# A change to a kernel

A Trainium2 kernel in Tile. Each change is traced through the code before it is run; then its result is given, and at the end why.

## The inputs

From the reference program:

~~~python
D_MODEL = 1024
BATCH = 1
SEQ = 4096
DEPTH = 1
D_HYENA = 768
D_LRU = 768
D_MIX = D_HYENA + D_LRU
N_HYENA_GROUPS = 12
N_LRU_HEADS = 12
LRU_HEAD_DIM = D_LRU // N_LRU_HEADS
D_IN = 4 * D_HYENA + 2 * D_LRU
HYENA_SHORT_CONV = 3
LRU_CONV = 4
FILTER_EMB_DIM = 33
FILTER_BANDS = (FILTER_EMB_DIM - 1) // 2
FILTER_HIDDEN = 64
FILTER_TARGET = 1e-2
FAST_DECAY_PCT = 0.3
SLOW_DECAY_PCT = 1.5
MIN_DECAY = math.log(FILTER_TARGET) / FAST_DECAY_PCT
MAX_DECAY = math.log(FILTER_TARGET) / SLOW_DECAY_PCT
LRU_C = 8.0
EPS = 1e-6
kernel_name = "hymba_hyena_rglru_bidir_block"
_drawn_inputs = setup_inputs
def setup_inputs(seed: int = 0) -> dict:
    key = jax.random.key(seed)
    ks = iter(jax.random.split(key, 40))
    f32 = jnp.float32
    def nrm(shape, scale):
        return jax.random.normal(next(ks), shape, f32) * scale
    x = jax.random.normal(next(ks), (BATCH, SEQ, D_MODEL), f32)
    a_c = jax.random.uniform(next(ks), (DEPTH, 2, D_LRU), f32, 0.9, 0.999)
    a_base = a_c ** (1.0 / LRU_C)
    lru_lam = jnp.log(a_base) - jnp.log1p(-a_base)
    return {
        "x": x,
        "norm_g": 1.0 + nrm((DEPTH, D_MODEL), 0.02),
        "w_in": nrm((DEPTH, D_MODEL, D_IN), D_MODEL ** -0.5),
        "hy_conv_w": nrm((DEPTH, HYENA_SHORT_CONV, 3 * D_HYENA), HYENA_SHORT_CONV ** -0.5),
        "hy_conv_b": nrm((DEPTH, 3 * D_HYENA), 0.02),
        "flt_w1": nrm((DEPTH, FILTER_EMB_DIM, FILTER_HIDDEN), FILTER_EMB_DIM ** -0.5),
        "flt_b1": nrm((DEPTH, FILTER_HIDDEN), 0.02),
        "flt_f1": 1.0 + nrm((DEPTH, FILTER_HIDDEN), 0.02),
        "flt_w2": nrm((DEPTH, FILTER_HIDDEN, FILTER_HIDDEN), FILTER_HIDDEN ** -0.5),
        "flt_b2": nrm((DEPTH, FILTER_HIDDEN), 0.02),
        "flt_f2": 1.0 + nrm((DEPTH, FILTER_HIDDEN), 0.02),
        "flt_w3": nrm((DEPTH, FILTER_HIDDEN, FILTER_HIDDEN), FILTER_HIDDEN ** -0.5),
        "flt_b3": nrm((DEPTH, FILTER_HIDDEN), 0.02),
        "flt_f3": 1.0 + nrm((DEPTH, FILTER_HIDDEN), 0.02),
        "flt_w4": nrm((DEPTH, FILTER_HIDDEN, 2 * D_HYENA), FILTER_HIDDEN ** -0.5),
        "hy_skip": nrm((DEPTH, D_HYENA), 0.5),
        "lru_conv_w": nrm((DEPTH, LRU_CONV, D_LRU), LRU_CONV ** -0.5),
        "lru_conv_b": nrm((DEPTH, D_LRU), 0.02),
        "lru_wa": nrm((DEPTH, 2, N_LRU_HEADS, LRU_HEAD_DIM, LRU_HEAD_DIM), LRU_HEAD_DIM ** -0.5),
        "lru_ba": nrm((DEPTH, 2, D_LRU), 0.02),
        "lru_wx": nrm((DEPTH, 2, N_LRU_HEADS, LRU_HEAD_DIM, LRU_HEAD_DIM), LRU_HEAD_DIM ** -0.5),
        "lru_bx": nrm((DEPTH, 2, D_LRU), 0.02),
        "lru_lam": lru_lam,
        "hy_out_g": 1.0 + nrm((DEPTH, D_HYENA), 0.02),
        "lru_out_g": 1.0 + nrm((DEPTH, D_LRU), 0.02),
        "w_out": nrm((DEPTH, D_MIX, D_MODEL), D_MIX ** -0.5),
        "final_g": 1.0 + nrm((D_MODEL,), 0.02),
    }
def setup_inputs(seed=0):
    import zlib
    import numpy as np
    out = dict(_drawn_inputs(seed))
    spreads = {}
    factors = {'norm_g': 3.19,
     'hy_conv_b': 4.44,
     'flt_b1': 8.0,
     'flt_f1': 8.0,
     'flt_b2': 8.0,
     'flt_f2': 8.0,
     'flt_b3': 8.0,
     'flt_f3': 64.0,
     'lru_ba': 25.488,
     'lru_bx': 23.331,
     'hy_out_g': 35.928,
     'lru_out_g': 33.237,
     'final_g': 7.85}
    for name, (base, spread) in spreads.items():
        noise = np.random.default_rng([zlib.crc32(name.encode()), seed]).standard_normal(out[name].shape)
        drawn = base * np.exp(spread * noise) if base else spread * noise
        out[name] = __import__('jax').numpy.asarray(drawn.astype(out[name].dtype))
    for name, factor in factors.items():
        out[name] = (out[name] * factor).astype(out[name].dtype)
    return out
~~~

## The kernel

This version passes the check below. Parts that the changes do not touch are left out, as marked.

~~~python
import itertools
import math
from contextlib import ExitStack
import numpy as np
import concourse.bass as bass
import concourse.tile as tile
from concourse import mybir
from concourse.masks import make_identity
from concourse._compat import with_exitstack
F32 = mybir.dt.float32
F32R = mybir.dt.float32r
AF = mybir.ActivationFunctionType
ALU = mybir.AluOpType
PSUM = bass.MemoryType.PSUM
DRAM = bass.MemoryType.DRAM
P = 128
L = 4096
D = 1024
C = 768
CB = C // P
KT = D // P
TC = 512
KH = 2
NR = 3
NE = 3
NO = 8
LEAD = 3
NCH = L // TC
NX = 9
S1 = 1.0
S2 = 1.0
X1 = 10
X2 = 16
S3 = 1.6
WU = 0.5
WM = 0.27
WI = 2.2
AHEAD = 3
EPS = 1e-6
TWO_PI = 2.0 * math.pi
# ... lines 41 to 43 left out
MAGIC = 1.5 * 2.0 ** 23
PI_LO = 3.1415925
def shape_constants():
# ... lines 47 to 49 left out
    bands = np.linspace(1e-4, 15, 16, dtype=f)
    ang = (w[:, None] * bands[None, :]).astype(f).astype(np.float64)
    z = np.concatenate([t[:, None], np.cos(ang), -np.sin(ang)], 1).astype(f)
    zf = np.zeros((P, L), f)
    zf[:33] = z.T
    zf[64:97, 1:] = z[:0:-1].T
    tn = np.zeros((P, 64), f)
    tn[:64] = -t.reshape(64, 64)
    trev = np.ones(L, f)
    trev[1:] = t[:0:-1]
    tn[64:] = -trev.reshape(64, 64)
    lo, hi = math.log(1e-2) / 0.3, math.log(1e-2) / 1.5
    absd = np.abs(np.linspace(lo, hi, C, dtype=f))[None, :]
    pp = np.arange(128)[:, None].astype(np.float64)
    k1 = np.arange(64)[None, :].astype(np.float64)
    fa = np.zeros((128, 128))
# ... lines 66 to 69 left out
    tb = np.zeros((128, 65, 128))
    ib = np.zeros((128, 65, 128))
    for k in range(65):
        th = TWO_PI * ((j[:, None] * (k + 128 * j[None, :])) % 8192) / 8192
        c, s = np.cos(th), np.sin(th)
        if k == 0 or k == 64:
            r = 0 if k == 0 else 64
            tb[r:r + 64, k, :64] = c
            tb[r:r + 64, k, 64:] = -s
        else:
            tb[:64, k, :64] = c
            tb[:64, k, 64:] = -s
            tb[64:, k, :64] = s
            tb[64:, k, 64:] = c
        wre = np.concatenate([c.T, s.T], 1)
        wim = np.concatenate([-s.T, c.T], 1)
# ... lines 86 to 88 left out
        if k == 64:
            wre = np.concatenate([np.zeros((64, 64)), c.T], 1)
            wim = np.concatenate([np.zeros((64, 64)), -s.T], 1)
        ib[:64, k], ib[64:, k] = wre, wim
    p64 = np.arange(64)[None, :].astype(np.float64)
    kk = np.arange(64)[:, None].astype(np.float64)
    fi = np.zeros((128, 64))
    fi[:64] = 2 * np.cos(TWO_PI * kk * p64 / 128) / 8192
    fi[0] = 1.0 / 8192
    fi[64:] = -2 * np.sin(TWO_PI * kk * p64 / 128) / 8192
    fi[64] = np.cos(math.pi * p64[0]) / 8192
    return dict(c_zf=zf, c_tn=tn, c_absd=absd.astype(f), c_fa=fa.astype(f), c_tb=tb.astype(f),
                c_ib=ib.astype(f), c_fi=fi.astype(f))
@with_exitstack
def tile_hymba_block(ctx: ExitStack, tc: tile.TileContext, a: dict, out: bass.AP, dbg=None):
    nc = tc.nc
    dram = ctx.enter_context(tc.tile_pool(name="dram", bufs=1, space=DRAM))
    cst = ctx.enter_context(tc.tile_pool(name="cst", bufs=1))
    xs = [[dram.tile([P, KH, TC], F32, name=f"xs{n}_{h}") for h in range(KT // KH)] for n in range(NCH)]
    xb_d = [dram.tile([P, L], F32, name=f"xbd{b}") for b in range(CB)]
    ut_d = dram.tile([L, C], F32, name="utd")
    x0_d = [dram.tile([P, L], F32, name=f"x0d{b}") for b in range(CB)]
    yt_d = dram.tile([L, C], F32, name="ytd")
    yl_d = [dram.tile([P, L], F32, name=f"yld{b}") for b in range(CB)]
    yf_d = [dram.tile([P, L], F32, name=f"yfd{b}") for b in range(CB)]
    s_d = [dram.tile([2, CB, P, TC], F32, name=f"sd{n}") for n in range(NCH)]
    ef_d = dram.tile([2, 64, 64, C], F32, name="efd")
    eu_d = dram.tile([2, 64, 64, C], F32, name="eud")
    ey_d = dram.tile([2, 64, 64, C], F32, name="eyd")
    ident = cst.tile([P, P], F32, name="ident")
    make_identity(nc, ident)
    identr = cst.tile([P, P], F32R, name="identr")
    nc.vector.tensor_copy(identr, ident)
    def flip(dst, src):
        nc.tensor.transpose(dst.bitcast(F32R), src, identr)
    ones = cst.tile([P, 1], F32, name="ones")
    nc.vector.memset(ones, 1.0)
    epsb = cst.tile([P, 1], F32, name="epsb")
    nc.vector.memset(epsb, EPS)
    rn = cst.tile([P, CB], F32, name="rn")
    main = ctx.enter_context(tc.tile_pool(name="main", bufs=1))
    psm = ctx.enter_context(tc.tile_pool(name="psm", bufs=1, space=PSUM))
    psctx = ExitStack()
    pcfg = dict(pool=psctx.enter_context(tc.tile_pool(name="psa", bufs=1, space=PSUM)), aux=2, hi=0)
    right = ExitStack()
    xpool = right.enter_context(tc.tile_pool(name="xpool", bufs=1, side="right"))
    NW = 8
    def mm_ps():
        return psm.tile([P, TC], F32, name="mm", bufs=2)
    def aux_ps():
        return pcfg["pool"].tile([P, 2, 512], F32, name="aux", bufs=pcfg["aux"])
# ... lines 140 to 149 left out
    def load_params(gi, eng):
        rows = xpool.tile([P, KT, P], F32, name="s4", bufs=2)[:, 0, :]
        nc.vector.memset(rows, 0.0)
        cols = cst.tile([P, P], F32, name=f"cols{gi}")
        r0 = 0
        for name, src, n in groups[gi]:
# ... lines 156 to 160 left out
        ps = aux_ps()[:, 0, 0:P]
        nc.tensor.transpose(ps, rows, ident)
        nc.vector.tensor_copy(cols, ps)
    def prm(name, i):
        t, c0 = par[name]
        return t[:, c0 + i:c0 + i + 1]
    half_b = cst.tile([P, 24], F32, name="half_b")
    sp4 = cst.tile([P, 12], F32, name="sp4")
    nsp4 = cst.tile([P, 12], F32, name="nsp4")
    fb = cst.tile([P, 3], F32, name="fb")
    def derived_params():
# ... lines 172 to 174 left out
        t = lambda n: cst.tile([P, 12], F32, name="sp_" + n)
# ... lines 176 to 195 left out
    x0w = cst.tile([P, 24], F32, name="x0w")
    def scale_x0_conv():
        hcw, c0 = par["hcw"]
        for k in range(3):
            nc.vector.tensor_tensor(x0w[:, 6 * k:6 * k + 6], hcw[:, c0 + 18 * k + 6:c0 + 18 * k + 12], rn, ALU.mult)
        hcb, c0 = par["hcb"]
        nc.vector.tensor_tensor(x0w[:, 18:24], hcb[:, c0 + 6:c0 + 12], rn, ALU.mult)
    halo = cst.tile([P, 24, 3], F32, name="halo")
    nc.gpsimd.memset(halo, 0.0)
    def split_x(raw):
        x = xpool.tile([P, 2, TC], F32R, name="x", bufs=NX)
        if pcfg["hi"] == 0:
            nc.gpsimd.tensor_copy(x[:, 0], raw)
        else:
            nc.scalar.activation(x[:, 0], raw, AF.Copy)
        nc.vector.tensor_tensor(x[:, 1], raw, x[:, 0].bitcast(F32), ALU.subtract)
        return x
    def phase_x():
        tiles = []
        with tc.tile_pool(name="xp", bufs=1, side="right") as xp:
            for n in range(NCH):
                xt = [xp.tile([P, D], F32, name="xt", bufs=4) for _ in range(4)]
                ss = xp.tile([P, 2, 4], F32, name="ss", bufs=2)
                for q in range(4):
                    t0 = n * TC + q * P
                    nc.sync.dma_start(xt[q], a["x"][0, t0:t0 + P, :])
                    for h in range(2):
                        sq = pcfg["pool"].tile([P, TC], F32, name="xt", bufs=1)
                        nc.scalar.activation(sq, xt[q][:, h * TC:(h + 1) * TC], AF.Square, accum_out=ss[:, h, q:q + 1])
                rt = xp.tile([P, 4], F32, name="rt", bufs=2)
# ... lines 226 to 228 left out
                for q in range(4):
                    nc.vector.tensor_scalar(xt[q], xt[q], rt[:, q:q + 1], None, op0=ALU.mult)
                chunk = []
                for kt in range(KT):
                    ps = pcfg["pool"].tile([P, TC], F32, name="xt", bufs=1)
                    for q in range(4):
                        nc.tensor.transpose(ps[:, q * P:(q + 1) * P], xt[q][:, kt * P:(kt + 1) * P], ident)
                    g = prm("ng", kt)
                    if kt % KH == 0:
                        raw = xpool.tile([P, KH, TC], F32, name="xraw", bufs=NR)
                    nc.scalar.activation(raw[:, kt % KH], ps, AF.Copy, scale=g)
                    chunk.append(split_x(raw[:, kt % KH]))
                    if kt % KH == KH - 1:
                        nc.sync.dma_start(xs[n][kt // KH], raw)
                yield chunk
    def load_x(n):
        chunk = []
        for h in range(KT // KH):
            raw = xpool.tile([P, KH, TC], F32, name="xraw", bufs=NR)
            nc.sync.dma_start(raw, xs[n][h])
            chunk += [split_x(raw[:, i]) for i in range(KH)]
        return chunk
    def load_w(e, i):
        stg = xpool.tile([P, KT, P], F32, name="s4", bufs=2)
        nc.sync.dma_start(stg, a["w_in"][0][:, e * P:(e + 1) * P].rearrange("(k p) e -> p k e", p=P))
        if i >= NW and "wx" not in pcfg:
            pcfg["wx"] = right.enter_context(tc.tile_pool(name="wx", bufs=1, side="right"))
        w = main.tile([P, 2, KT, P], F32R, name="w", bufs=NW) if i < NW else \
            pcfg["wx"].tile([P, 2, KT, P], F32R, name="w", bufs=2)
        nc.vector.tensor_copy(w[:, 0], stg)
        nc.vector.tensor_tensor(w[:, 1], stg, w[:, 0].bitcast(F32), ALU.subtract)
        return w
    def inproj(passes, chunks):
        nxt = next(chunks)
        wt = [load_w(e, i) for i, e in enumerate(passes[0])]
        for pi, es in enumerate(passes):
            after = passes[pi + 1] if pi + 1 < len(passes) else []
            wn = []
            for n in range(NCH):
                x = nxt
                for i, (e, w) in enumerate(zip(es, wt)):
                    if i == AHEAD and n + 1 < NCH:
                        nxt = next(chunks) if pi == 0 else load_x(n + 1)
                    if i == AHEAD and n + 1 == NCH and after:
                        nxt = load_x(0)
                    ps = mm_ps()
                    for kt in range(KT):
                        nc.tensor.matmul(ps, lhsT=w[:, 0, kt, :], rhs=x[kt][:, 0], start=kt == 0, stop=False)
                        nc.tensor.matmul(ps, lhsT=w[:, 0, kt, :], rhs=x[kt][:, 1], start=False, stop=False)
                        nc.tensor.matmul(ps, lhsT=w[:, 1, kt, :], rhs=x[kt][:, 0], start=False, stop=kt == KT - 1)
                    consume(n, e, ps)
                    if n + 1 == NCH:
                        if i == 0:
                            next(chunks, None)
                        wn += [load_w(f, i + k) for k, f in enumerate(after[i:] if i + 1 == len(es) else after[i:i + 1])]
                    yield
            wt = wn
    def conv(n, hi, ps, w, b):
        K = len(w)
        last = n == NCH - 1
        R = xpool.tile([P, TC + 8], F32, name="raw", bufs=2)
        nc.gpsimd.tensor_copy(R[:, 0:K - 1], halo[:, hi, 0:K - 1])
        nc.scalar.activation(R[:, K - 1:K - 1 + TC], ps, AF.Copy)
        if last:
            nc.gpsimd.memset(R[:, K - 1 + TC:TC + 2 * K - 3], 0.0)
        else:
            nc.gpsimd.tensor_copy(halo[:, hi, 0:K - 1], R[:, TC:TC + K - 1])
        skip = K - 2 if n == 0 else 0
        N = TC + (K - 2 if last else 0)
        y = xpool.tile([P, TC + 8], F32, name="cv", bufs=3)
        if pcfg["hi"] == 0:
            nc.gpsimd.tensor_scalar(y[:, :N], R[:, 0:N], w[0], b, op0=ALU.mult, op1=ALU.add)
        else:
            nc.scalar.activation(y[:, :N], R[:, 0:N], AF.Identity, scale=w[0], bias=b)
        for k in range(1, K):
            nc.vector.scalar_tensor_tensor(y[:, :N], R[:, k:k + N], w[k], y[:, :N], op0=ALU.mult, op1=ALU.add)
        return y, skip, N, n * TC - (K - 2)
    def store_conv(res, dst):
        y, skip, N, t0 = res
        nc.sync.dma_start(dst[:, t0 + skip:t0 + N], y[:, skip:N])
    hold = {}
    def store_u(b, res):
        y, skip, N, t0 = res
        dst = ut_d[:, b * P:(b + 1) * P]
        ps = pcfg["pool"].tile([P, 4, P], F32, name="tp", bufs=1)
        for q in range(4):
            nc.tensor.transpose(ps[:, q, :], y[:, q * P:(q + 1) * P], ident)
        th = xpool.tile([P, 4, P], F32, name="ut", bufs=2)
        nc.scalar.activation(th, ps, AF.Copy)
        if skip:
            nc.sync.dma_start(dst[0:P - 1], th[1:, 0, :])
            nc.sync.dma_start(dst[P - 1:4 * P - 1].rearrange("(q t) c -> t q c", t=P), th[:, 1:, :])
        else:
            nc.sync.dma_start(dst[t0:t0 + TC].rearrange("(q t) c -> t q c", t=P), th)
        if N > TC:
            ps = pcfg["pool"].tile([P, 4, P], F32, name="tp", bufs=1)
            nc.tensor.transpose(ps[0:1, 0, :], y[:, TC:TC + 1], ident)
            th = xpool.tile([P, 4, P], F32, name="ut", bufs=2)
            nc.scalar.activation(th[0:1, 0], ps[0:1, 0], AF.Copy)
            nc.sync.dma_start(dst[L - 1:L], th[0:1, 0])
    def consume(n, e, ps):
        if 24 <= e < 30:
            i = e - 24
            store_conv(conv(n, 18 + i, ps, [prm("lcw", 6 * k + i) for k in range(4)], prm("lcb", i)), xb_d[i])
        elif e < 18:
            if 6 <= e < 12:
                r = conv(n, e, ps, [x0w[:, 6 * k + e - 6:6 * k + e - 5] for k in range(3)], x0w[:, 12 + e:13 + e])
            else:
                r = conv(n, e, ps, [prm("hcw", 18 * k + e) for k in range(3)], prm("hcb", e))
            if e < 6:
                hold[e] = r
            elif e < 12:
                store_conv(r, x0_d[e - 6])
            else:
                y, N = r[0], r[2]
                nc.vector.tensor_tensor(y[:, :N], y[:, :N], hold.pop(e - 12)[0][:, :N], ALU.mult)
                store_u(e - 12, r)
        else:
            g = xpool.tile([P, TC + 8], F32, name="cv", bufs=3)
            nc.scalar.activation(g[:, :TC], ps, AF.Silu)
            r, i = (0, e - 18) if e < 24 else (1, e - 30)
            nc.sync.dma_start(s_d[n][r, i], g[:, :TC])
    def phase_lru():
        T = 1024
        NT = L // T
        with tc.tile_pool(name="lru", bufs=1) as lp:
            for b in range(CB):
                wg = lp.tile([P, 4, P], F32, name="wg")
# ... lines 357 to 362 left out
                for d in range(2):
# ... lines 364 to 367 left out
                    for pair in (order[0:2], order[2:4]):
                        part = []
                        for n in pair:
                            sl = slice(n * T, (n + 1) * T)
                            xb = lp.tile([P, T], F32, name="xb", bufs=2)
                            nc.sync.dma_start(xb, xb_d[b][:, sl])
                            aa = lp.tile([P, T], F32, name="aa", bufs=3)
                            bb = lp.tile([P, T], F32, name="bb", bufs=3)
                            th = lp.tile([P, T], F32, name="th", bufs=2)
                            m2 = lp.tile([P, T], F32, name="m2", bufs=2)
                            for gi, t in enumerate((th, bb)):
                                ps = aux_ps()
                                for h in range(2):
                                    nc.tensor.matmul(ps[:, h], lhsT=wg[:, 2 * d + gi, :], rhs=xb[:, h * 512:(h + 1) * 512],
                                                     start=True, stop=True)
                                nc.scalar.activation(t, ps.rearrange("p h t -> p (h t)"), AF.Tanh, scale=0.5,
                                                     bias=half_b[:, 12 * gi + c:12 * gi + c + 1])
                            nc.scalar.activation(aa, th, AF.Exp, scale=col(nsp4), bias=col(nsp4))
                            nc.scalar.activation(th, th, AF.Tanh, scale=col(sp4), bias=col(sp4))
                            nc.vector.tensor_tensor(m2, aa, aa, ALU.mult)
                            nc.vector.scalar_tensor_tensor(m2, m2, 1.0, th, op0=ALU.add, op1=ALU.mult)
                            nc.vector.scalar_tensor_tensor(bb, bb, 1.0, xb, op0=ALU.add, op1=ALU.mult)
                            part.append((n, sl, aa, bb, m2))
                            yield
                        for _, _, _, _, m2 in part:
                            nc.scalar.activation(m2, m2, AF.Sqrt, scale=0.25)
                        for n, sl, aa, bb, m2 in part:
# ... lines 395 to 398 left out
                            if d == 0:
                                ini = 0.0 if prev is None else prev[:, T - 1:T]
                                nc.vector.tensor_tensor_scan(bb, aa, bb, ini, op0=ALU.mult, op1=ALU.add)
                                nc.sync.dma_start(yf_d[b][:, sl], bb)
                            else:
                                hf = lp.tile([P, T], F32, name="hf", bufs=1)
                                nc.sync.dma_start(hf, yf_d[b][:, sl])
                                ini = 0.0 if prev is None else prev[:, 0:1]
                                nc.vector.tensor_tensor_scan(bb[:, ::-1], aa[:, ::-1], bb[:, ::-1], ini,
                                                             op0=ALU.mult, op1=ALU.add)
                                nc.gpsimd.tensor_tensor(hf, hf, bb, ALU.add)
                                nc.sync.dma_start(yl_d[b][:, sl], hf)
                            prev = bb
                        yield
    def split(dst, src):
        nc.scalar.activation(dst[:, 0], src, AF.Copy)
        nc.vector.tensor_tensor(dst[:, 1], src, dst[:, 0].bitcast(F32), ALU.subtract)
    def mm3(ps, lhs, rhs):
        for h in range(2):
            for i, (x, y) in enumerate(((0, 0), (0, 1), (1, 0))):
                nc.tensor.matmul(ps[:, h, :NH], lhsT=lhs[:, x], rhs=rhs[:, y, h * NH:(h + 1) * NH], start=i == 0, stop=i == 2)
    NH = 384
    def hv(t):
        return t[:, :, 0:NH]
    def cv2(t):
        return t.rearrange("p (h c) -> p h c", h=2)
    def phase_filter():
        with ExitStack() as st:
            hid = []
            for i in range(2):
                t = st.enter_context(tc.tile_pool(name=f"hid{i}", bufs=1)).tile([P, 2048], F32, name=f"hid{i}")
                nc.sync.dma_start(t, a["c_zf"][:, i * 2048:(i + 1) * 2048])
                hid.append(t)
            yield
            with tc.tile_pool(name="flm", bufs=1) as fm:
                T = 1024
                for li, (nm, kk_) in enumerate((("w1", 33), ("w2", 64), ("w3", 64))):
                    wb = fm.tile([P, P], F32, name="b" + nm)
                    nc.vector.memset(wb, 0.0)
                    nc.sync.dma_start(wb[0:kk_, 0:64], a["flt_" + nm][0])
                    nc.sync.dma_start(wb[64:64 + kk_, 64:], a["flt_" + nm][0])
                    for n in range(L // T):
                        hc = hid[n // 2][:, n % 2 * T:(n % 2 + 1) * T]
                        ps = aux_ps()
                        for q in range(2):
                            nc.tensor.matmul(ps[:, q], lhsT=wb, rhs=hc[:, q * 512:(q + 1) * 512], start=True, stop=True)
                        ar = fm.tile([P, T], F32, name="ar", bufs=2)
                        nc.scalar.activation(ar, ps.rearrange("p h t -> p (h t)"), AF.Identity, scale=prm(f"f{li + 1}", 0),
                                             bias=fb[:, li:li + 1])
                        kk = fm.tile([P, T], F32, name="kk", bufs=2)
# ... lines 449 to 456 left out
            fw = st.enter_context(tc.tile_pool(name="flt", bufs=1))
            w4 = fw.tile([P, 2, C], F32R, name="w4")
            w4f = fw.tile([P, C], F32, name="win", bufs=2)
# ... lines 460 to 462 left out
            absd = fw.tile([P, C], F32, name="absd")
            nc.sync.dma_start(absd, a["c_absd"].partition_broadcast(P)[:, 0, :])
            tn = fw.tile([P, 64], F32, name="tn")
            nc.sync.dma_start(tn, a["c_tn"])
            faf = fw.tile([P, C], F32, name="win", bufs=2)[:, 0:P]
            nc.sync.dma_start(faf, a["c_fa"])
            fa = fw.tile([P, 2, P], F32R, name="fa")
            split(fa, faf)
            lhs = []
            for i in range(2):
                t = fw.tile([P, 2, 64], F32, name=f"lh{i}")
                nc.gpsimd.memset(t, 0.0)
                lhs.append(t)
            acc = fw.tile([P, C], F32, name="acc")
# ... lines 477 to 479 left out
            for j in list(range(1, 64)) + [0]:
# ... lines 481 to 485 left out
                lr = fw.tile([P, 2, P], F32R, name="lr", bufs=2)
# ... lines 487 to 489 left out
                win = fw.tile([P, C], F32, name="win", bufs=2)
# ... lines 491 to 493 left out
                kw = fw.tile([P, C], F32, name="kw", bufs=3)
# ... lines 495 to 497 left out
                if j == 0:
# ... lines 499 to 503 left out
                    skr = fw.tile([P, C], F32, name="win", bufs=2)[0:1]
# ... lines 505 to 510 left out
                kr = fw.tile([P, 2, C], F32R, name="kr", bufs=1)
# ... lines 512 to 517 left out
    def phase_u():
        JB = 2
        with tc.tile_pool(name="uu", bufs=1) as up:
            f0 = up.tile([P, P], F32, name="f0")
            nc.sync.dma_start(f0[0:64], a["c_fa"][0:64])
            nc.sync.dma_start(f0[64:], a["c_fa"][0:64])
            fu = up.tile([P, 2, P], F32R, name="fu")
            nc.vector.tensor_copy(fu[:, 0], f0)
            nc.vector.tensor_tensor(fu[:, 1], f0, fu[:, 0].bitcast(F32), ALU.subtract)
            ev = eu_d.rearrange("r k j c -> (r k) j c")
            uv = ut_d.rearrange("(p j) c -> p j c", j=64)
            for g in range(64 // JB):
                ui = up.tile([64, JB, C], F32, name="uin", bufs=3)
                nc.sync.dma_start(ui, uv[:, g * JB:(g + 1) * JB, :])
                t = up.tile([P, JB, C], F32R, name="ut", bufs=2)
                nc.vector.tensor_copy(t[0:64], ui)
                nc.vector.tensor_tensor(t[64:], ui, t[0:64].bitcast(F32), ALU.subtract)
                stg = up.tile([P, JB, C], F32, name="ustg", bufs=3)
                for j in range(JB):
                    ps = aux_ps()
                    for h in range(2):
                        for w in range(2):
                            nc.tensor.matmul(ps[:, h, :NH], lhsT=fu[:, w], rhs=t[:, j, h * NH:(h + 1) * NH],
                                             start=w == 0, stop=w == 1)
                    nc.scalar.activation(cv2(stg[:, j]), hv(ps), AF.Copy)
                nc.sync.dma_start(ev[:, g * JB:(g + 1) * JB, :], stg)
                yield WU
    sgn = cst.tile([P, 1], F32, name="sgn")
    nc.vector.memset(sgn[0:64], -1.0)
    nc.vector.memset(sgn[64:], 1.0)
    def phase_mid():
        with tc.tile_pool(name="mid", bufs=1) as mp:
            def load(src, s, name):
                t = mp.tile([P, C], F32, name=name, bufs=3)
                nc.sync.dma_start(t, src[:, s].rearrange("r j c -> r j c"))
                return t
            def tabs(k):
                r = []
                for nm in ("c_tb", "c_ib"):
                    t = mp.tile([P, P], F32, name=nm, bufs=3)
                    nc.sync.dma_start(t, a[nm][:, k, :])
                    r.append(t)
                return r
            def dft(w, t):
                ps = aux_ps()
                for h in range(2):
                    nc.tensor.matmul(ps[:, h, :NH], lhsT=w, rhs=t[:, h * NH:(h + 1) * NH], start=True, stop=True)
                return hv(ps)
            def spectrum(ef, eu, tb):
                ph = dft(tb, ef)
                ha = mp.tile([P, C], F32, name="ha", bufs=2)
                hb = mp.tile([P, C], F32, name="hb", bufs=2)
                nc.scalar.activation(cv2(ha)[0:64], ph[0:64], AF.Copy)
                nc.vector.tensor_copy(cv2(ha)[64:], ph[0:64])
                nc.scalar.activation(cv2(hb)[64:], ph[64:], AF.Copy)
                nc.scalar.activation(cv2(hb)[0:64], ph[64:], AF.Copy)
                pu = dft(tb, eu)
                us = mp.tile([P, C], F32, name="us", bufs=2)
                nc.scalar.activation(cv2(us)[0:64], pu[64:], AF.Copy)
                nc.vector.tensor_copy(cv2(us)[64:], pu[0:64])
                r = mp.tile([P, C], F32, name="r", bufs=2)
                nc.vector.tensor_tensor(cv2(r), pu, cv2(ha), ALU.mult)
                nc.gpsimd.tensor_tensor(us, us, hb, ALU.mult)
                nc.vector.scalar_tensor_tensor(r, us, sgn, r, op0=ALU.mult, op1=ALU.add)
                return r
            def inverse(terms, s):
                ps = aux_ps()
                for h in range(2):
                    for m, (w, t) in enumerate(terms):
                        nc.tensor.matmul(ps[:, h, :NH], lhsT=w, rhs=t[:, h * NH:(h + 1) * NH], start=m == 0,
                                         stop=m == len(terms) - 1)
                o = mp.tile([P, C], F32, name="o", bufs=2)
                nc.scalar.activation(cv2(o), hv(ps), AF.Copy)
                nc.sync.dma_start(ey_d[:, s].rearrange("r j c -> r j c"), o)
            pend = None
            for k in range(64):
                ef, eu = load(ef_d, k, "ef"), load(eu_d, k, "eu")
                terms = []
                for kk in ((0, 64) if k == 0 else (k,)):
                    tb, ib = tabs(kk)
                    terms.append((ib, spectrum(ef, eu, tb)))
                    yield WM
                if pend is not None:
                    inverse(*pend)
                yield WM
                pend = (terms, k)
            inverse(*pend)
    def phase_iy():
        with tc.tile_pool(name="iy", bufs=1) as ip:
            fz = ip.tile([P, 2, P], F32, name="fz")
            nc.vector.memset(fz, 0.0)
            for i in range(2):
                nc.sync.dma_start(fz[:, i, 64 * i:64 * i + 64], a["c_fi"])
            fi = ip.tile([P, 2, 2, P], F32R, name="fi")
            nc.vector.tensor_copy(fi[:, 0], fz)
            nc.vector.tensor_tensor(fi[:, 1], fz, fi[:, 0].bitcast(F32), ALU.subtract)
            ev = ey_d.rearrange("r k j c -> (r k) j c")
            yv = yt_d.rearrange("(p j) c -> j p c", j=64)
            for g in range(32):
                e = ip.tile([P, 2, C], F32, name="e", bufs=NE)
                nc.sync.dma_start(e, ev[:, 2 * g:2 * g + 2, :])
                es = ip.tile([P, 2, 2, C], F32R, name="es", bufs=2)
                nc.scalar.activation(es[:, 0], e, AF.Copy)
                nc.vector.tensor_tensor(es[:, 1], e, es[:, 0].bitcast(F32), ALU.subtract)
                ps = aux_ps()
                for h in range(2):
                    m = 0
                    for i in range(2):
                        for fp, ep in ((0, 0), (0, 1), (1, 0)):
                            nc.tensor.matmul(ps[:, h, :NH], lhsT=fi[:, fp, i], rhs=es[:, ep, i, h * NH:(h + 1) * NH],
                                             start=m == 0, stop=m == 5)
                            m += 1
                o = ip.tile([P, C], F32, name="yo", bufs=3)
                nc.scalar.activation(cv2(o), hv(ps), AF.Copy)
                for i in range(2):
                    nc.sync.dma_start(yv[2 * g + i], o[64 * i:64 * i + 64])
                yield WI
    def phase_out():
        T = 256
        NM = L // T
        with tc.tile_pool(name="oa", bufs=1) as oa, tc.tile_pool(name="ob", bufs=1, side="right") as ob:
            os_ = {}
            wos = {}
            gfin = []
            def load_wo(i):
                stg = oa.tile([P, D], F32, name="ostg", bufs=1)
                nc.sync.dma_start(stg, a["w_out"][0, i * P:(i + 1) * P, :])
                g = prm("hog", i) if i < CB else prm("log", i - CB)
                w = (main.tile([P, 2, KT, P], F32R, name="w", bufs=NW) if len(wos) < NW
                     else ob.tile([P, 2, KT, P], F32R, name=f"w{i}")).rearrange("p h k e -> p h (k e)")
                nc.scalar.activation(w[:, 0], stg, AF.Copy, scale=g)
                nc.vector.scalar_tensor_tensor(w[:, 1], stg, g, w[:, 0].bitcast(F32), op0=ALU.mult, op1=ALU.subtract)
                wos[i] = w
            def prepare(m, r):
                sl = slice(m * T, (m + 1) * T)
                if m not in os_:
                    os_[m] = []
                    for q in range(2):
                        o = ob.tile([P, D], F32, name="o", bufs=NO)
                        nc.sync.dma_start(o, a["x"][0, m * T + q * P:m * T + (q + 1) * P, :])
                        os_[m].append(o)
                S = oa.tile([P, CB, T], F32, name="S", bufs=2)
                t0 = m * T % TC
                nc.sync.dma_start(S, s_d[m * T // TC][r].rearrange("i p t -> p i t")[:, :, t0:t0 + T])
                y = oa.tile([P, CB, T], F32, name="y", bufs=2)
                for b in range(CB):
                    nc.sync.dma_start(y[:, b, :], (x0_d, yl_d)[r][b][:, sl])
                if r == 0:
                    for q in range(2):
                        yt = ob.tile([P, C], F32R, name="yt", bufs=3)
                        nc.sync.dma_start(yt.bitcast(F32), yt_d[m * T + q * P:m * T + (q + 1) * P, :])
                        for h in range(2):
                            ps = mm_ps()[:, :NH].rearrange("p (b t) -> p b t", t=P)
                            for b in range(3):
                                flip(ps[:, b], yt[:, (3 * h + b) * P:(3 * h + b + 1) * P])
                            v = y[:, 3 * h:3 * h + 3, q * P:(q + 1) * P]
                            nc.vector.tensor_tensor(v, ps, v, ALU.mult)
                nc.vector.tensor_tensor(S, S, y, ALU.mult)
                nc.scalar.activation(y, y, AF.Square)
                A = oa.tile([P, 2, CB, T], F32R, name="A", bufs=2)
                nc.scalar.activation(A[:, 0], S, AF.Copy)
                nc.vector.tensor_tensor(A[:, 1], S, A[:, 0].bitcast(F32), ALU.subtract)
                sy = ob.tile([P, T], F32, name="sy", bufs=2)
                nc.vector.tensor_reduce(sy, y.rearrange("p b t -> p t b"), axis=mybir.AxisListType.X, op=ALU.add)
                pss = mm_ps()[:, 0:2]
                for q in range(2):
                    nc.tensor.matmul(pss[:, q:q + 1], lhsT=sy[:, q * P:(q + 1) * P], rhs=ones, start=True, stop=True)
                rr = ob.tile([P, 2], F32, name="rr", bufs=4)
                nc.scalar.activation(rr, pss, AF.Sqrt, scale=1.0 / C, bias=epsb)
                nc.vector.reciprocal(rr, rr)
                return A, rr
            def project(m, r, A, rr):
                for q in range(2):
                    ps = aux_ps()
                    for h in range(2):
                        sl = slice(h * 512, (h + 1) * 512)
                        for b in range(CB):
                            w = wos[r * CB + b]
                            ht, lt = A[:, 0, b, q * P:(q + 1) * P], A[:, 1, b, q * P:(q + 1) * P]
                            nc.tensor.matmul(ps[:, h], lhsT=ht, rhs=w[:, 0, sl], start=b == 0, stop=False)
                            nc.tensor.matmul(ps[:, h], lhsT=ht, rhs=w[:, 1, sl], start=False, stop=False)
                            nc.tensor.matmul(ps[:, h], lhsT=lt, rhs=w[:, 0, sl], start=False, stop=b == CB - 1)
# ... lines 700 to 702 left out
            def finish(m):
                for q, o in enumerate(os_.pop(m)):
                    sq = ob.tile([P, D], F32, name="osq", bufs=2)
                    fs = ob.tile([P, 1], F32, name="fs", bufs=4)
                    nc.scalar.activation(sq, o, AF.Square, accum_out=fs)
                    nc.scalar.activation(fs, fs, AF.Sqrt, scale=1.0 / D, bias=epsb)
                    nc.vector.reciprocal(fs, fs)
                    nc.vector.scalar_tensor_tensor(sq, o, fs, gfin[0], op0=ALU.mult, op1=ALU.mult)
                    nc.sync.dma_start(out[0, m * T + q * P:m * T + (q + 1) * P, :], sq)
# ... lines 712 to 717 left out
            for i, t in enumerate(tasks):
                nxt = prepare(*tasks[i + 1]) if i + 1 < len(tasks) else None
                if i == 0:
                    for j in range(CB):
                        load_wo(j)
                    gfin.append(ob.tile([P, D], F32, name="gfin"))
# ... lines 724 to 729 left out
    def weave(*streams):
        st = [[g, n, 0.0] for g, n in streams]
        while st:
            x = min(st, key=lambda v: v[2] / v[1])
            try:
                w = next(x[0])
                x[2] += 1.0 if w is None else w
            except StopIteration:
                st.remove(x)
    proj = inproj([[24, 25, 26, 27, 28, 29] + uvp(0), uvp(1) + uvp(2) + uvp(3) + uvp(4) + uvp(5),
                   list(range(6, 12)) + [18, 19, 20], [21, 22, 23] + list(range(30, 36))], phase_x())
    flt = phase_filter()
    load_params(0, nc.gpsimd)
    for _ in range(4):
        next(proj)
# ... lines 745 to 747 left out
    weave((itertools.islice(proj, 20), 20), (itertools.islice(flt, 12), 12))
    weave((itertools.islice(proj, 40 + X1), 40 + X1), (flt, 32 * 1.6 * S1))
    scale_x0_conv()
    weave((itertools.islice(proj, 80 + X2 - X1), 80 + X2 - X1), (phase_lru(), 72 * S2))
    psctx.close()
    pcfg.update(pool=psctx.enter_context(tc.tile_pool(name="psb", bufs=1, space=PSUM)), aux=3, hi=1)
    weave((proj, 144 - X2), (itertools.chain(phase_u(), phase_mid(), phase_iy()), (32 * WU + 129 * WM + 32 * WI) * S3))
    right.close()
    phase_out()
    psctx.close()
    if dbg:
        for name, dst in dbg.items():
            src = dict(x0=x0_d, xb=xb_d, yl=yl_d)[name]
            for b in range(CB):
                nc.sync.dma_start(dst[b * P:(b + 1) * P], src[b])
_INS = ['x', 'norm_g', 'w_in', 'hy_conv_w', 'hy_conv_b', 'flt_w1', 'flt_b1', 'flt_f1', 'flt_w2', 'flt_b2', 'flt_f2',
        'flt_w3', 'flt_b3', 'flt_f3', 'flt_w4', 'hy_skip', 'lru_conv_w', 'lru_conv_b', 'lru_wa', 'lru_ba', 'lru_wx',
        'lru_bx', 'lru_lam', 'hy_out_g', 'lru_out_g', 'w_out', 'final_g']
def kernel(**inputs):
# ... lines 767 to 772 left out
    for name, v in given.items():
        arrays[f"in_{name}_dram"] = v
        args[name] = nc.dram_tensor(f"in_{name}_dram", v.shape, mybir.dt.from_np(v.dtype), kind="ExternalInput").ap()
    out = nc.dram_tensor("out_0_dram", (1, L, D), F32, kind="ExternalOutput").ap()
    with tile.TileContext(nc, schedule_with_timeline_sim=True) as tc:
        tile_hymba_block(tc, args, out)
    r = _run(nc, [arrays], core_ids=[0])
    return r.results[0]["out_0_dram"]
~~~

## The check

Each version is built for the chip and then run in the instruction-level simulator with its race detector on. The run must end, and the outputs must be finite and agree with the reference within bounds. A version can fail by a data race, a semaphore race, a deadlock, NaN or inf, wrong values, a read of memory that it has not written, or a refusal by the build. The simulator fills memory that was never written with NaN and refuses most reads of bytes that still belong to an earlier tile. Tile gives a tile its slot at its first write; tiles of one tag take their slots in the order in which the code first writes them, while other ready work may be reordered; a deadlock over slots is found when the kernel is built.

## Change 1, to the kernel above

~~~diff
--- before.py
+++ after.py
@@ -29,7 +29,7 @@
 NX = 9
 S1 = 1.0
 S2 = 1.0
-X1 = 10
+X1 = 14
 X2 = 16
 S3 = 1.6
 WU = 0.5
@@ -97,8 +97,7 @@
     fi[0] = 1.0 / 8192
     fi[64:] = -2 * np.sin(TWO_PI * kk * p64 / 128) / 8192
     fi[64] = np.cos(math.pi * p64[0]) / 8192
-    return dict(c_zf=zf, c_tn=tn, c_absd=absd.astype(f), c_fa=fa.astype(f), c_tb=tb.astype(f),
-                c_ib=ib.astype(f), c_fi=fi.astype(f))
+    return dict(c_zf=zf, c_tn=tn, c_absd=absd.astype(f), c_fa=fa.astype(f), c_tabs=np.stack([tb, ib], 2).astype(f), c_fi=fi.astype(f))
 @with_exitstack
 def tile_hymba_block(ctx: ExitStack, tc: tile.TileContext, a: dict, out: bass.AP, dbg=None):
     nc = tc.nc
@@ -117,10 +116,6 @@
     ey_d = dram.tile([2, 64, 64, C], F32, name="eyd")
     ident = cst.tile([P, P], F32, name="ident")
     make_identity(nc, ident)
-    identr = cst.tile([P, P], F32R, name="identr")
-    nc.vector.tensor_copy(identr, ident)
-    def flip(dst, src):
-        nc.tensor.transpose(dst.bitcast(F32R), src, identr)
     ones = cst.tile([P, 1], F32, name="ones")
     nc.vector.memset(ones, 1.0)
     epsb = cst.tile([P, 1], F32, name="epsb")
@@ -248,13 +243,15 @@
             nc.sync.dma_start(raw, xs[n][h])
             chunk += [split_x(raw[:, i]) for i in range(KH)]
         return chunk
+    wx = {}
     def load_w(e, i):
         stg = xpool.tile([P, KT, P], F32, name="s4", bufs=2)
         nc.sync.dma_start(stg, a["w_in"][0][:, e * P:(e + 1) * P].rearrange("(k p) e -> p k e", p=P))
-        if i >= NW and "wx" not in pcfg:
-            pcfg["wx"] = right.enter_context(tc.tile_pool(name="wx", bufs=1, side="right"))
+        if i >= NW and i not in wx:
+            wx[i] = ExitStack()
+            pcfg[i] = wx[i].enter_context(tc.tile_pool(name=f"wx{i}", bufs=1, side="right"))
         w = main.tile([P, 2, KT, P], F32R, name="w", bufs=NW) if i < NW else \
-            pcfg["wx"].tile([P, 2, KT, P], F32R, name="w", bufs=2)
+            pcfg[i].tile([P, 2, KT, P], F32R, name="w", bufs=1)
         nc.vector.tensor_copy(w[:, 0], stg)
         nc.vector.tensor_tensor(w[:, 1], stg, w[:, 0].bitcast(F32), ALU.subtract)
         return w
@@ -282,6 +279,8 @@
                             next(chunks, None)
                         wn += [load_w(f, i + k) for k, f in enumerate(after[i:] if i + 1 == len(es) else after[i:i + 1])]
                     yield
+            for i in [i for i in wx if i >= NW + 1]:
+                wx.pop(i).close()
             wt = wn
     def conv(n, hi, ps, w, b):
         K = len(w)
@@ -313,7 +312,7 @@
         ps = pcfg["pool"].tile([P, 4, P], F32, name="tp", bufs=1)
         for q in range(4):
             nc.tensor.transpose(ps[:, q, :], y[:, q * P:(q + 1) * P], ident)
-        th = xpool.tile([P, 4, P], F32, name="ut", bufs=2)
+        th = xpool.tile([P, KT, P], F32, name="s4", bufs=2)[:, 0:4]
         nc.scalar.activation(th, ps, AF.Copy)
         if skip:
             nc.sync.dma_start(dst[0:P - 1], th[1:, 0, :])
@@ -323,7 +322,7 @@
         if N > TC:
             ps = pcfg["pool"].tile([P, 4, P], F32, name="tp", bufs=1)
             nc.tensor.transpose(ps[0:1, 0, :], y[:, TC:TC + 1], ident)
-            th = xpool.tile([P, 4, P], F32, name="ut", bufs=2)
+            th = xpool.tile([P, KT, P], F32, name="s4", bufs=2)[:, 0:4]
             nc.scalar.activation(th[0:1, 0], ps[0:1, 0], AF.Copy)
             nc.sync.dma_start(dst[L - 1:L], th[0:1, 0])
     def consume(n, e, ps):
@@ -401,7 +400,7 @@
                                 nc.vector.tensor_tensor_scan(bb, aa, bb, ini, op0=ALU.mult, op1=ALU.add)
                                 nc.sync.dma_start(yf_d[b][:, sl], bb)
                             else:
-                                hf = lp.tile([P, T], F32, name="hf", bufs=1)
+                                hf = lp.tile([P, T], F32, name="hf", bufs=2)
                                 nc.sync.dma_start(hf, yf_d[b][:, sl])
                                 ini = 0.0 if prev is None else prev[:, 0:1]
                                 nc.vector.tensor_tensor_scan(bb[:, ::-1], aa[:, ::-1], bb[:, ::-1], ini,
@@ -413,10 +412,11 @@
     def split(dst, src):
         nc.scalar.activation(dst[:, 0], src, AF.Copy)
         nc.vector.tensor_tensor(dst[:, 1], src, dst[:, 0].bitcast(F32), ALU.subtract)
-    def mm3(ps, lhs, rhs):
+    def mm3(ps, lhs, rhs, first=True, last=True):
         for h in range(2):
             for i, (x, y) in enumerate(((0, 0), (0, 1), (1, 0))):
-                nc.tensor.matmul(ps[:, h, :NH], lhsT=lhs[:, x], rhs=rhs[:, y, h * NH:(h + 1) * NH], start=i == 0, stop=i == 2)
+                nc.tensor.matmul(ps[:, h, :NH], lhsT=lhs[:, x], rhs=rhs[:, y, h * NH:(h + 1) * NH],
+                                 start=first and i == 0, stop=last and i == 2)
     NH = 384
     def hv(t):
         return t[:, :, 0:NH]
@@ -547,21 +547,23 @@
     nc.vector.memset(sgn[64:], 1.0)
     def phase_mid():
         with tc.tile_pool(name="mid", bufs=1) as mp:
-            def load(src, s, name):
-                t = mp.tile([P, C], F32, name=name, bufs=3)
-                nc.sync.dma_start(t, src[:, s].rearrange("r j c -> r j c"))
+            def load(src, s, name, eng):
+                t = mp.tile([P, 2, C], F32R, name=name, bufs=2)
+                raw = t[:, 1].bitcast(F32)
+                nc.sync.dma_start(raw, src[:, s].rearrange("r j c -> r j c"))
+                nc.scalar.activation(t[:, 0], raw, AF.Copy)
+                eng.tensor_tensor(t[:, 1], raw, t[:, 0].bitcast(F32), ALU.subtract)
                 return t
             def tabs(k):
-                r = []
-                for nm in ("c_tb", "c_ib"):
-                    t = mp.tile([P, P], F32, name=nm, bufs=3)
-                    nc.sync.dma_start(t, a[nm][:, k, :])
-                    r.append(t)
-                return r
+                t = mp.tile([P, 2, 2, P], F32R, name="tabs", bufs=2)
+                raw = mp.tile([P, 2, P], F32, name="traw", bufs=2)
+                nc.sync.dma_start(raw, a["c_tabs"][:, k])
+                nc.gpsimd.tensor_copy(t[:, 0], raw)
+                nc.gpsimd.tensor_tensor(t[:, 1], raw, t[:, 0].bitcast(F32), ALU.subtract)
+                return t[:, :, 0], t[:, :, 1]
             def dft(w, t):
                 ps = aux_ps()
-                for h in range(2):
-                    nc.tensor.matmul(ps[:, h, :NH], lhsT=w, rhs=t[:, h * NH:(h + 1) * NH], start=True, stop=True)
+                mm3(ps, w, t)
                 return hv(ps)
             def spectrum(ef, eu, tb):
                 ph = dft(tb, ef)
@@ -572,26 +574,26 @@
                 nc.scalar.activation(cv2(hb)[64:], ph[64:], AF.Copy)
                 nc.scalar.activation(cv2(hb)[0:64], ph[64:], AF.Copy)
                 pu = dft(tb, eu)
-                us = mp.tile([P, C], F32, name="us", bufs=2)
+                us = mp.tile([P, C], F32, name="us", bufs=1)
                 nc.scalar.activation(cv2(us)[0:64], pu[64:], AF.Copy)
                 nc.vector.tensor_copy(cv2(us)[64:], pu[0:64])
-                r = mp.tile([P, C], F32, name="r", bufs=2)
+                r = mp.tile([P, C], F32, name="r", bufs=3)
                 nc.vector.tensor_tensor(cv2(r), pu, cv2(ha), ALU.mult)
                 nc.gpsimd.tensor_tensor(us, us, hb, ALU.mult)
                 nc.vector.scalar_tensor_tensor(r, us, sgn, r, op0=ALU.mult, op1=ALU.add)
-                return r
+                rs = mp.tile([P, 2, C], F32R, name="rs", bufs=2)
+                split(rs, r)
+                return rs
             def inverse(terms, s):
                 ps = aux_ps()
-                for h in range(2):
-                    for m, (w, t) in enumerate(terms):
-                        nc.tensor.matmul(ps[:, h, :NH], lhsT=w, rhs=t[:, h * NH:(h + 1) * NH], start=m == 0,
-                                         stop=m == len(terms) - 1)
-                o = mp.tile([P, C], F32, name="o", bufs=2)
+                for m, (w, t) in enumerate(terms):
+                    mm3(ps, w, t, m == 0, m == len(terms) - 1)
+                o = mp.tile([P, C], F32, name="r", bufs=3)
                 nc.scalar.activation(cv2(o), hv(ps), AF.Copy)
                 nc.sync.dma_start(ey_d[:, s].rearrange("r j c -> r j c"), o)
             pend = None
             for k in range(64):
-                ef, eu = load(ef_d, k, "ef"), load(eu_d, k, "eu")
+                ef, eu = load(ef_d, k, "ef", nc.vector), load(eu_d, k, "eu", nc.gpsimd)
                 terms = []
                 for kk in ((0, 64) if k == 0 else (k,)):
                     tb, ib = tabs(kk)
@@ -636,6 +638,8 @@
         T = 256
         NM = L // T
         with tc.tile_pool(name="oa", bufs=1) as oa, tc.tile_pool(name="ob", bufs=1, side="right") as ob:
+            identr = ob.tile([P, P], F32R, name="identr")
+            nc.vector.tensor_copy(identr, ident)
             os_ = {}
             wos = {}
             gfin = []
@@ -669,7 +673,7 @@
                         for h in range(2):
                             ps = mm_ps()[:, :NH].rearrange("p (b t) -> p b t", t=P)
                             for b in range(3):
-                                flip(ps[:, b], yt[:, (3 * h + b) * P:(3 * h + b + 1) * P])
+                                nc.tensor.transpose(ps[:, b].bitcast(F32R), yt[:, (3 * h + b) * P:(3 * h + b + 1) * P], identr)
                             v = y[:, 3 * h:3 * h + 3, q * P:(q + 1) * P]
                             nc.vector.tensor_tensor(v, ps, v, ALU.mult)
                 nc.vector.tensor_tensor(S, S, y, ALU.mult)
@@ -752,6 +756,7 @@
     psctx.close()
     pcfg.update(pool=psctx.enter_context(tc.tile_pool(name="psb", bufs=1, space=PSUM)), aux=3, hi=1)
     weave((proj, 144 - X2), (itertools.chain(phase_u(), phase_mid(), phase_iy()), (32 * WU + 129 * WM + 32 * WI) * S3))
+    wx.pop(NW).close()
     right.close()
     phase_out()
     psctx.close()
~~~

### Trace

1. The hunks, in diff order.
- `X1 = 14`: moves four projection items from the third weave to the second.
- `c_tabs`: stacks `tb` and `ib` into [128, 65, 2, 128].
- `identr` and `flip` leave `cst`; `identr` is remade in pool `ob`.
- `load_w`: one right-side pool per index (`wx8`, `wx9`), bufs 1 each, in place of one pool with two slots.
- End of each pass in `inproj`: closes every `wx` pool with index 9 or more.
- `store_u`: `th` moves from tag `ut` to tag `s4`.
- `hf`: bufs 2.
- `mm3`: gains `first` and `last`.
- `phase_mid`: `load` makes hi/lo pairs (`ef`, `eu`, bufs 2). `tabs` makes one tile per k (`tabs` bufs 2, `traw` bufs 2). `us` gets bufs 1, `r` bufs 3, `rs` is new with bufs 2, and `o` joins tag `r`.
- `phase_out`: `identr` in `ob`, direct transposes.
- `wx.pop(NW).close()` is added before `right.close()`.

2. `X1`. The proj counts are 4 + 20 + 54 + 82 + 128 = 288. Covering 36 columns needs passes of 8, 10, 9 and 9, times 8 chunks: 64 + 80 + 72 + 72 = 288. The sums still close.

3. `c_tabs`. `a["c_tabs"][:, k]` is [128, 2, 128], matching `raw` of [P, 2, P]. Index 0 is `tb` and index 1 is `ib`, matching the return `t[:, :, 0], t[:, :, 1]`. Some lines of `kernel` ahead of the loop that fills `args` are left out.

4. `identr`. `nc.vector.tensor_copy(identr, ident)` in `phase_out` precedes every `prepare`, and no other printed line uses `flip`. The name has a writer before its first read.

5. `wx` pools. On the last chunk of pass 0, i = 7 is the last of 8, so `after[7:]` loads indices 7, 8 and 9; `wx8` then `wx9` open. By then `next(chunks, None)` at i = 0 has closed `xp`, so right-side nesting holds. The next resume of `inproj` runs `for i in [i for i in wx if i >= NW + 1]: wx.pop(i).close()`. That closes `wx9` before pass 1, although pass 1 multiplies by that tile on all 8 chunks. Who can take those 8 KiB? `lru` opens around item 78, inside pass 1. Its size is 2 + 8 + 12 + 12 + 8 + 8 + 8 = 58 KiB, and whether it reaches that far depends on left-out `cst` tiles. How the builder treats a tile used after its pool closes is not shown in the printed lines. This is a genuine hazard whose outcome stays open.

6. `s4` sharing. `th` is traced in `consume(n, e, ps)` before the `load_w` of the same i. A staging tile is freed once `w` is written, which needs only the matmuls of that i, already traced. No later `th` is needed by those matmuls, so no ring forms. `th[1:, 0, :]` on the [P, 4, P] view keeps its shape.

7. `mm3` flags. `ps` is [P, 2, 512] fp32, so each h has its own 2 KiB bank. With two terms, bank h sees start at term 0, i = 0, and stop at term 1, i = 2. The Trainium skill says a first matmul clears bits only in the bank its output touches, so nesting h inside the terms does not disturb the other half. That closes on `start=first and i == 0`.

8. `load` in `phase_mid`. The DMA writes `t[:, 1]`, ACT reads it into `t[:, 0]`, and the subtract rewrites `t[:, 1]` in place at equal addresses. All three accesses are on one tile, so Tile orders them. GpSimd operands are all in SBUF. No fault there.

9. Slots of `tabs`, by hand. One tile now carries both `tb` and `ib`, and `ib` is kept in `terms` until `inverse(*pend)`.
- k = 0 runs `for kk in (0, 64)`: T(0) takes slot 0 and T(64) takes slot 1. `pend` is None, so no inverse is issued; `pend` becomes both terms.
- k = 1: `tabs(1)` is called before `inverse(*pend)`. T(1) is the third tile of the tag, with `bufs=2`. Its first write, `nc.gpsimd.tensor_copy(t[:, 0], raw)`, must wait for T(0) to be released.
- T(0)'s last reader is `inverse` for k = 0, through `mm3(ps, w, t, ...)` with w = `ib`.
The earlier version had three slots each for `c_tb` and `c_ib`, which held exactly kk = 0, 64 and 1.

10. Can `inverse` for k = 0 simply be scheduled ahead? It does not read T(1), so data alone would permit it. Its PSUM tile is `aux_ps()`, tag `aux`. The first writes of that tag are in code order: ph(0), pu(0), ph(64), pu(64), ph(1), pu(1), then inv(0). ph(1) is `dft(tb, ef)` with tb from T(1). So inv(0) waits for ph(1), by the order of tag `aux`. ph(1) waits for T(1), by data. T(1) waits for T(0)'s slot, and that slot waits for inv(0). The ring is closed.

11. Could something break the ring? `aux` has three slots, but the obstacle is order, not count. The woven `proj` items use tag `mm`, not `aux`, and depend on none of this. The split into T's two halves does not help, since a slot frees as a whole. The ring holds on every schedule.

12. Remaining tags. `rs`: rs(0), rs(64) and rs(1) in two slots make rs(1) wait for inv(0), but inv(0) needs only ph(1) and pu(1) ahead of it in `aux`, and these do not read rs. That alone would resolve. `r` with `o`: `o` follows r(1), which is third of three slots; r(0) is freed by its `split`. `us` with one slot is freed by the scalar_tensor_tensor. For a middle k, such as 30, T(29) and T(30) fill two slots and T(31) follows inv(29), which is traced before it. Only k = 1 locks.

13. Weighing. The slot ring in `tabs` at k = 1 is certain and is met when the schedule is built. The early close of `wx9` may add a refusal or a race, but that rests on builder behaviour not shown. The forecast is a deadlock found at build: `tabs` with bufs 2 holds T(0) and T(64) while T(1) is needed ahead of the inverse that frees them.

Verdict before the run: it deadlocks (chance of passing: 4 in 100).

### Result

The version deadlocked.

~~~text
DeadlockException: Deadlock detected!
Tile traw_12233 (needed by I-12234, InstDMACopy from kernel.py::560) is waiting for a slot of tag 'traw' (without tag= or offset=, a tile's tag is its name) of pool 'mid' (bufs=2); all of that tag's slots are held by traw_12121, traw_12180.
Tile ef_12224 (needed by I-12225, InstDMACopy from kernel.py::553) is waiting for a slot of tag 'ef' (without tag= or offset=, a tile's tag is its name) of pool 'mid' (bufs=2); all of that tag's slots are held by ef_12112, ef_12171.
Tile tabs_12120 (needed by I-12123, InstTensorCopy from kernel.py::561) is waiting for a slot of tag 'tabs' (without tag= or offset=, a tile's tag is its name) of pool 'mid' (bufs=2); all of that tag's slots are held by tabs_12008, tabs_12043.
Tile eu_12228 (needed by I-12229, InstDMACopy from kernel.py::553) is waiting for a slot of tag 'eu' (without tag= or offset=, a tile's tag is its name) of pool 'mid' (bufs=2); all of that tag's slots are held by eu_12116, eu_12175.
If the tiles on a line above must be live at the same time, raise bufs= for their tag or give some of them another tag.
  line 782, in kernel: with tile.TileContext(nc, schedule_with_timeline_sim=True) as tc:
~~~

## Trying a fix

Steps 9 and 10 found this ring: tabs_12120 is T(1), its TensorCopy at line 561 waiting while tabs_12008 and tabs_12043 hold T(0) and T(64). The ef, eu and traw lines queue behind it. Step 5's early `wx9` close is mended too.

~~~diff
--- before.py
+++ after.py
@@ -280,5 +280,5 @@
                         wn += [load_w(f, i + k) for k, f in enumerate(after[i:] if i + 1 == len(es) else after[i:i + 1])]
                     yield
-            for i in [i for i in wx if i >= NW + 1]:
+            for i in [i for i in wx if i >= max(len(after), NW + 1)]:
                 wx.pop(i).close()
             wt = wn
@@ -556,10 +556,13 @@
                 return t
             def tabs(k):
-                t = mp.tile([P, 2, 2, P], F32R, name="tabs", bufs=2)
-                raw = mp.tile([P, 2, P], F32, name="traw", bufs=2)
+                raw = mp.tile([P, 2, P], F32, name="traw", bufs=1)
                 nc.sync.dma_start(raw, a["c_tabs"][:, k])
-                nc.gpsimd.tensor_copy(t[:, 0], raw)
-                nc.gpsimd.tensor_tensor(t[:, 1], raw, t[:, 0].bitcast(F32), ALU.subtract)
-                return t[:, :, 0], t[:, :, 1]
+                r = []
+                for i, (nm, n) in enumerate((("tb", 2), ("ib", 3))):
+                    t = mp.tile([P, 2, P], F32R, name=nm, bufs=n)
+                    nc.gpsimd.tensor_copy(t[:, 0], raw[:, i])
+                    nc.gpsimd.tensor_tensor(t[:, 1], raw[:, i], t[:, 0].bitcast(F32), ALU.subtract)
+                    r.append(t)
+                return r
             def dft(w, t):
                 ps = aux_ps()
~~~

Three `ib` slots hold k = 0, 64 and 1, and `tb` is freed by its two transforms, so the first inverse no longer waits on itself. The tables keep 6 KiB: 2 for `tb`, 3 for `ib`, 1 for `traw`. `wx9` now lasts through pass 1; `lru` grows 4 KiB while `ut` gave up 4. Left-out tiles leave the space total and a hidden second fault as risks, but passing is likelier. Chance of passing: 82 in 100.

The patched version passed the check.

The pass confirms that three `ib` slots clear the ring and that the tables fit with `traw` at `bufs=1`; the patched version was not run on a chip. The patch cures the fault without reordering code. It gives up the shared table tile and the second staging buffer. The `wx9` hunk was not tested alone and is not proven necessary.

## Why change 1 failed

The deciding rule is Tile's: tiles of one tag are first written in code order, whatever their data would allow. The message shows the full tag; the place of the inverse behind the `dft` tiles in tag `aux` comes from the code.

Before the change, `c_tb` and `c_ib` had `bufs=3` each, enough for tables 0, 64 and 1 together. Of the two halves, the inverse one is kept in `terms` until `inverse(*pend)`.

On a chip. The build stops while the instructions are being ordered, so no program exists and nothing reaches a chip.

The trace in hindsight. The verdict was right. Steps 9 and 10 decided it and hold. The message shows the slot half of the ring; it does not name the `aux` order.

Further recounts hold: 4 + 20 + 54 + 82 + 128 = 288, seven `aux` tiles up to the first inverse, 58 KiB of printed `lru` tiles.

Step 5 left the close of `wx9` before pass 1 open. The failed build named no tile of that pool, and the patched version closes it after pass 1, so the printed runs do not tell whether the early close would have failed. Step 3 rested on left-out lines of `kernel`; the pass settles that the new table reaches the kernel.

To carry over. When two tiles are merged into one with fewer slots, count how many are live at the irregular first trip (here k = 0 takes two) up to the last reader. Then check whether anything, such as another tag's code order, makes that reader wait for work that needs the next tile.
